# A change to a kernel

A Trainium2 kernel in raw Bass. Each change is traced through the code before it is run; then its result is given, and at the end why.

## The inputs

From the reference program:

~~~python
D_MODEL = 1024
BATCH = 1
SEQ = 512
DEPTH = 1
HEAD_DIM = 64
SSD_HEADS = 16
SSD_GROUPS = 2
SSD_STATE = 128
SSD_CONV = 4
SSD_CHUNK = 128
SSD_WIDTH = SSD_HEADS * HEAD_DIM
SSD_BC_WIDTH = SSD_GROUPS * SSD_STATE
SSD_XBC_WIDTH = SSD_WIDTH + 2 * SSD_BC_WIDTH
FOX_HEADS = 16
FOX_WIDTH = FOX_HEADS * HEAD_DIM
Q_BLOCK = 128
MIX_WIDTH = SSD_WIDTH + FOX_WIDTH
D_FF = 2816
FFN_CONV = 3
NORM_EPS = 1e-6
Z_END = SSD_WIDTH
XBC_END = Z_END + SSD_XBC_WIDTH
DT_END = XBC_END + SSD_HEADS
Q_END = DT_END + FOX_WIDTH
K_END = Q_END + FOX_WIDTH
V_END = K_END + FOX_WIDTH
IN_COLS = V_END + FOX_HEADS
PLE_DIM = 256
EPS = 1e-6
RET_HEADS = 4
RET_DK = 128
RET_DV = 128
RET_CHUNK = 128
SWA_HEADS = 8
SWA_KV_HEADS = 2
SWA_GROUP = SWA_HEADS // SWA_KV_HEADS
SWA_HD = 64
WINDOW = 128
N_GROUPS = 4
EXPERTS_PER_GROUP = 8
N_EXPERTS = N_GROUPS * EXPERTS_PER_GROUP
EXPERT_FF = 256
TOP_K = 2
RET_QK = RET_HEADS * RET_DK
RET_V = RET_HEADS * RET_DV
SWA_Q = SWA_HEADS * SWA_HD
def setup_inputs(seed=0):
    out = dict(first_inputs(seed))
    for name, value in second_inputs(seed + 1).items():
        if name != "x":
            out[name + "_2"] = value
    return out
def setup_inputs(seed=0):
    import zlib
    import numpy as np
    out = dict(_drawn_inputs(seed))
    spreads = {}
    factors = {'fox_q_norm_w': 6.348,
     'fox_k_norm_w': 5.681,
     'ffn_conv_b': 2.714,
     'mix_norm_g_2': 3.065,
     'ret_gn_g_2': 5.331,
     'ret_gn_b_2': 5.211,
     'q_norm_g_2': 8.0,
     'k_norm_g_2': 6.74,
     'attn_sinks_2': 115.165,
     'ffn_norm_g_2': 2.806,
     'b_router_group_2': 18.085,
     'b_router_expert_2': 6.475,
     'ple_gate_norm_g_2': 38.424,
     'ple_norm_g_2': 125.081}
    for name, (base, spread) in spreads.items():
        noise = np.random.default_rng([zlib.crc32(name.encode()), seed]).standard_normal(out[name].shape)
        drawn = base * np.exp(spread * noise) if base else spread * noise
        out[name] = jnp.asarray(drawn.astype(out[name].dtype))
    for name, factor in factors.items():
        out[name] = (out[name] * factor).astype(out[name].dtype)
    return out
~~~

## The kernel

This version passes the check below. Parts that the changes do not touch are left out, as marked.

~~~python
from contextlib import ExitStack
import numpy as np
import concourse.bass as bass
from concourse import mybir
F32 = mybir.dt.float32
F32R = mybir.dt.float32r
BF16 = mybir.dt.bfloat16
I32 = mybir.dt.int32
ALU = mybir.AluOpType
ACT = mybir.ActivationFunctionType
AX = mybir.AxisListType
P = 128
S = 512
T = S // P
D = 1024
DC = D // P
# ... lines 17 to 25 left out
NG, EG = 4, 8
NE = NG * EG
EF = 256
CAP = 64
MAIN = NE // 2
OVER = 2 * S // CAP // 2
TILES = MAIN + OVER
RING = 8
RB_SLOT = 76
RB_WHICH = RB_SLOT + CAP
RB_TILE = RB_WHICH + 2 * 2 * S // P
RB_THR = RB_TILE + 2 * TILES
RB_PART = RB_THR + 7
NRB = RB_PART + 1
NOROW = 4096
# ... lines 41 to 53 left out
FIRST, UNITS = {}, {}
# ... lines 55 to 59 left out
MOE_AT = FIRST["moe"]
XU = MAIN * PIECES
def nth_split(u):
    return u if u < MOE_AT + XU else u - XU
# ... lines 64 to 81 left out
    def wait(self, n=None):
        self.eng.wait_ge(self.sem, self.n if n is None else n)
    def link(self, ins):
        self.mark(ins)
        self.wait()
def bass_two_blocks(nc, x, cst_d, rows_d, mats_d, bias_d, ident_d, identb_d, maskT_d, maskL_d, rb_d, tri_d,
                    pT_d, wstream, wexp, out):
    ctx = ExitStack()
    with ctx:
# ... lines 91 to 98 left out
        hi = at("hi", [P, RING, 512], F32R, 32)
        lo = at("lo", [P, RING, 512], F32R, 48)
        cst = at("cst", [P, NCST], F32, 64)
        ident = at("ident", [P, P], F32, 65.375)
# ... lines 103 to 183 left out
        t1 = at("t1", [P, 4, S], F32, A + 64)
# ... lines 185 to 189 left out
        slotO = at("slotO", [P, 2, 12, 512], F32, A + 44.25)
        Ye = at("Ye", [P, 2, D], F32, A)
        XT = [at(f"XT{i}", [P, DC, P], F32, A + 8 + 4 * i) for i in range(2)]
# ... lines 193 to 197 left out
        sidx = at("sidx", [P, 2, TILES], I32, A + 43)
# ... lines 199 to 201 left out
        hot = at("hot", [P, 2 * T, CAP], F32, A + 2)
        rowof = at("rowof", [P, 2 * T, 2, 2 * TILES], F32, A + 4)
        ovq = at("ovq", [P, 7, NE], F32, A + 7)
        tile1 = at("tile1", [P, 2 * T, 2 * TILES], F32, A + 12)
# ... lines 206 to 208 left out
        R = at("R", [P, 24, T, 36], F32, A + 64)
        pTl = at("pTl", [P, 2, S], F32R, A + 77.5)
        rb = at("rb", [P, NRB], F32, A + 81.5)
# ... lines 212 to 214 left out
        pTh = at("pTh", [P, 2, S], F32R, A + 87.5)
        ovw = at("ovw", [P, 5, NE], F32, A + 91.5)
        rq_w = at("rq_w", [P, 6, 2, T], F32, 66.9375)
# ... lines 218 to 227 left out
        ps = ctx.enter_context(nc.psum_tensor("ps", [P, 8, 512], F32))
# ... lines 229 to 232 left out
        hi_ready, lo_ready, unit_used = sem("hi_ready"), sem("lo_ready"), sem("unit_used")
        act_c, dve_c, pool_c = sem("act_c"), sem("dve_c"), sem("pool_c")
# ... lines 235 to 254 left out
        b2c, mats_loaded, rq_x, rk_tr, kz_ready, ry_mm, yr_t, yr_hi, yr_lo = [
# ... lines 256 to 262 left out
        lg_sb, lg_tr, xg_st, mb_ready, rk_mm, map_ready, map_mm, sidx_ready, x_tr, xt_d, xe_zero, o_full, o_mm = [
# ... lines 264 to 277 left out
        def col(name, i=0, n=1):
            c0 = COLS[name][0] + i
            return cst[:, c0:c0 + n]
        def col_at(name, i):
            return col(name, i) if isinstance(i, int) else cst[:, bass.ds(COLS[name][0] + i, 1)]
        def act_split(act, u, n=1):
            for i in range(u, u + n):
# ... lines 285 to 289 left out
                if i >= FIRST["pg0"]:
                    act.activation(hi[:, i % RING, :], raw[:, i % RING, :], ACT.Identity,
                                   scale=col("nple", i % 8)).then_inc(hi_ready, 1)
# ... lines 293 to 303 left out
        def mm3(pe, o, ah, al, bh, bl, start, stop):
            pe.matmul(o, al, bh, start=start, stop=False)
            pe.matmul(o, ah, bl, start=False, stop=False)
            return pe.matmul(o, ah, bh, start=False, stop=stop)
        def pe_tokens(pe, u, nk, s, Lh, Ll, k0=0, ready=None, first=True, last=True, free=None):
            for c in range(nk):
                if ready is not None:
                    pe.wait_ge(ready[0], ready[1] + c + 1)
                pe.wait_ge(lo_ready, nth_split(u + c) + 1)
                w = (u + c) % RING
                for t in range(T):
                    if free is not None and c == 0 and free[1] + t + 1 > 0:
                        pe.wait_ge(free[0], free[1] + t + 1)
                    mm = mm3(pe, ps[:, 4 * s + t, :], Lh[:, k0 + c, t * P:(t + 1) * P], Ll[:, k0 + c, t * P:(t + 1) * P],
                             hi[:, w, :], lo[:, w, :], first and c == 0, last and c == nk - 1)
                mm.then_inc(unit_used, 1)
# ... lines 320 to 343 left out
        def act_norm(act, n, xnb, wname, HTh=HTh, between=lambda: None):
# ... lines 345 to 353 left out
            for c in range(DC):
                act.wait_ge(n_tr, DC * n + c + 1)
                act.activation(HTh[:, c, :], ps[:, c, :], ACT.Identity,
                               scale=col(wname, c)).then_inc(n_hi, 1)
# ... lines 358 to 391 left out
        def dve_add_norm(dve, ch, n, xnb, wname, name, s_):
            for t in range(T):
                if t < T - 1:
                    dve.wait_ge(tok_out, 3 * (n - 1) + t + 1)
                else:
                    dve.wait_ge(unit_used, FIRST[name] + UNITS[name])
# ... lines 398 to 417 left out
        def idle_turns(pe, bank, n):
            for i in range(n):
                pe.transpose(ps[:, bank, i % 4 * P:(i % 4 + 1) * P], ident[:, :], ident[:, :])
# ... lines 421 to 457 left out
        def PE_B2(pe):
# ... lines 459 to 462 left out
            pe.wait_ge(b2c, 4)
            pe_tokens(pe, U["rv"], 8, 0, HTh, HTl)
            pe.wait_ge(b2c, 8)
            pe_features(pe, U["rg"], 8, 1, HTh, HTl)
            pe.wait_ge(b2c, 12)
# ... lines 468 to 471 left out
            for h in range(RH):
                pe.wait_ge(b2c, 13 + h)
# ... lines 474 to 501 left out
            for i in range(4):
                pe.wait_ge(lo_ready, U["skv"] + i + 1)
                w = (U["skv"] + i) % RING
                for t in range(T):
                    if i == 0:
                        pe.wait_ge(b2c, 17 + t)
# ... lines 508 to 512 left out
                mm.then_inc(unit_used, 1)
            def gates0(u0, u1):
                for i in range(u0, u1):
                    u = U["gr0"] + i
                    pe.wait_ge(lo_ready, u + 1)
# ... lines 518 to 520 left out
                    mm.then_inc(unit_used, 1)
            pe.wait_ge(yr_t, RH)
            gates0(0, 5)
            pe.wait_ge(b2c, 24)
# ... lines 525 to 572 left out
            def gates(u0, u1):
                for i in range(u0, u1):
                    u = U["gr1"] + i
                    pe.wait_ge(lo_ready, u + 1)
                    for j in range(4):
                        if i % 8 == 0:
                            pe.wait_ge(b2c, 25 + i // 2 + j)
                        mm = mm3(pe, ps[:, 4 + j, :], hi[:, u % RING, j * P:(j + 1) * P], lo[:, u % RING, j * P:(j + 1) * P],
                                 HTh[:, i % 8, :], HTl[:, i % 8, :], i % 8 == 0, i % 8 == 7)
                    mm.then_inc(unit_used, 1)
# ... lines 583 to 598 left out
            for b in range(2):
                if b:
                    pe.wait_ge(m_r, 4)
                else:
                    pe.wait_ge(b2c, 36)
# ... lines 604 to 612 left out
        def ACT_B2(act, w, ch):
            U = FIRST
            act_add_norm(act, 2, xn2, "nmix2")
            def copy(dst, src, name, func=ACT.Copy, after=()):
                def piece():
                    act.wait_ge(unit_used, FIRST[name] + UNITS[name])
                    for s_, v_ in after:
                        act.wait_ge(s_, v_)
                    act.activation(dst, src, func).then_inc(b2c, 1)
# ... lines 622 to 631 left out
            for h in range(RH):
                act.wait_ge(yr_t, h + 1)
                act.activation(yrh[:, h, :], ryt[:, h, :], ACT.Copy).then_inc(yr_hi, 1)
# ... lines 635 to 638 left out
            for c in range(4):
                act.wait_ge(s_tr, c + 1)
                act.activation(sqT[:, c, :], ps[:, c, :], ACT.Identity, scale=small[:, 19:20]).then_inc(qT_done, 1)
            def weights(h):
# ... lines 643 to 648 left out
                act.activation(sfst[:, 3, b_, :], sfst[:, 1, b_, :], ACT.Exp, bias=col("sink", h)).then_inc(fx_exp, 1)
            def transposed(h):
# ... lines 651 to 653 left out
                act.activation(sPT[h % 2][:, 0:512], ps[:, 2, :], ACT.Copy).then_inc(fx_pA, 1)
            def output(p):
                act.wait_ge(fx_pv, H1 // 2 + p + 1)
                act.activation(ysh[:, p, :], ps[:, 2, :], ACT.Copy).then_inc(fx_hi, 1)
# ... lines 658 to 683 left out
            for b in range(2):
                w.upto((U["so1"], U["mo0"])[b] + 4)
                for j in range(4):
                    act.wait_ge(m_t, 4 * b + j + 1)
                    act.activation(MTh[:, 4 * b + j, :], t1[:, j, :], ACT.Copy).then_inc(mix_hi, 1)
# ... lines 689 to 691 left out
        def DVE_B2(dve, w, ch):
# ... lines 693 to 701 left out
            def rqx_h(h):
                def piece():
                    dve.wait_ge(b2c, h + 1)
# ... lines 705 to 710 left out
            for c in range(T - 1):
                dve.wait_ge(rk_tr, c + 1)
                dve.tensor_tensor(per_chunk(kz[:, c, :]), per_chunk(ps[:, c, :]),
                                  col("zeta", 0, RH).unsqueeze(2).broadcast_to([P, RH, P]), ALU.mult).then_inc(kz_ready, 1)
# ... lines 715 to 737 left out
            dve.tensor_scalar(rrs[:, :].unsqueeze(2), rmv[:, :, 1:2], EPS, None, ALU.add).then_inc(rvar, 1)
# ... lines 739 to 746 left out
            for h in range(RH):
                dve.wait_ge(mix_tr, DC + h + 1)
                ch.link(dve.tensor_scalar(ryt[:, h, :], ps[:, 4 + h, :], col("gng", h), col("gnb", h), ALU.mult, ALU.add))
                dve.wait_ge(b2c, 13 + h)
                dve.tensor_tensor(ryt[:, h, :], ryt[:, h, :], rg[:, h, :], ALU.mult).then_inc(yr_t, 1)
            for t in range(T):
                dve.wait_ge(b2c, 17 + t)
# ... lines 754 to 759 left out
            for t in range(T):
                dve.wait_ge(b2c, 21 + t)
# ... lines 762 to 782 left out
            for g in range(SKV):
                dve.wait_ge(s_tr, 5 + g)
                dve.tensor_scalar(skT[:, g, :], ps[:, g, :], col("skw"), None, ALU.mult).then_inc(kT_done, 1)
# ... lines 786 to 851 left out
            def merge(b, then1, then2):
                for j in range(4):
                    dve.wait_ge(unit_used, U[f"ro{b}"] + 4)
                    if b:
                        dve.wait_ge(mix_lo, 2 * DC + 4)
                    dve.wait_ge(b2c, 36)
                    dve.tensor_tensor(t1[:, j, :], ps[:, j, :], gr[:, 4 * b + j, :], ALU.mult).then_inc(m_r, 1)
                w.upto(then1)
                for j in range(4):
                    dve.wait_ge(unit_used, U[f"so{b}"] + 4)
                    dve.wait_ge(b2c, 40)
# ... lines 863 to 867 left out
                    dve.tensor_tensor(t1[:, j, :], t1[:, j, :], t2[:, j, :], ALU.add).then_inc(m_t, 1)
# ... lines 869 to 873 left out
            def residual2(name, s_, b):
                def make(t):
                    def piece():
                        dve.wait_ge(unit_used, FIRST[name] + UNITS[name])
# ... lines 878 to 888 left out
            dve.tensor_tensor(pTl[:, :, :], pTf[:, :, :], pTh[:, :, :].bitcast(F32), ALU.subtract).then_inc(p_lo, 1)
            w.upto(U["ple0"] + 2)
            DVE_MOE(dve, w, ch)
        def POOL_B2(pool):
# ... lines 893 to 899 left out
            for i, (h0, n) in enumerate(((0, 8), (8, 2))):
                pool.wait_ge(qk_ss, 2 + i)
                pool.tensor_tensor(sst[:, 2, :, h0:h0 + n], sst[:, 1, :, h0:h0 + n],
                                   small[:, 48:49].unsqueeze(2).broadcast_to([P, T, n]), ALU.pow).then_inc(rpow, 1)
            POOL_MOE(pool)
        def PE_MOE(pe):
            U = FIRST
            pe_add_norm(pe, 3, xn3, 7)
            for u in range(2):
                pe.wait_ge(lo_ready, U["wr"] + u + 1)
                w = (U["wr"] + u) % RING
                for j in range(4):
                    c = 4 * u + j
                    pe.wait_ge(ht_lo, 24 + c + 1)
                    mm = mm3(pe, ps[:, 0, :], hi[:, w, j * P:(j + 1) * P], lo[:, w, j * P:(j + 1) * P],
                             HTh[:, c, :], HTl[:, c, :], c == 0, c == DC - 1)
                mm.then_inc(unit_used, 1)
            pe.wait_ge(lg_sb, 1)
            for t in range(T):
                tr = pe.transpose(ps[:, 1, t * 36:(t + 1) * 36], LgT[:, t * P:(t + 1) * P], ident[0:36, 0:36])
            tr.then_inc(lg_tr, 1)
            pe.wait_ge(ht_lo, 32)
            pe.wait_ge(p_lo, 1)
            pe_tokens(pe, U["ple0"], 2, 1, pTh, pTl)
            pe.wait_ge(mb_ready, 1)
            pe.wait_ge(route_loaded, 32)
            for t in range(T + 1):
                for t_ in range(min(t, T - 1) + 1):
# ... lines 928 to 942 stand in the diff
                    pe.wait_ge(xt_d, 2 * n)
                for c in range(DC):
                    tr = pe.transpose(ps[:, c // 4, c % 4 * P:(c % 4 + 1) * P], XE[:, n % 2, c * P:(c + 1) * P], ident[:, :])
# ... lines 946 to 952 stand in the diff
                if n >= 2:
                    pe.wait_ge(e_h, n - 1)
                if j >= MAIN:
                    pe.wait_ge(o_full, 32 * (j - MAIN + 1))
                for c in range(DC):
                    if c == 4:
                        pe.wait_ge(xt_d, 2 * n + 2)
                    if j < MAIN and c % 2 == 0:
                        pe.wait_ge(raw_full[(j * PIECES + c // 2) % RING], 16 * ((MOE_AT + j * PIECES + c // 2) // RING + 1))
                    for e in range(2):
                        mm = pe.matmul(ps[CAP * e:CAP * e + CAP, 2 + n % 2, :], XT[n % 2][:, c, CAP * e:CAP * e + CAP],
                                       W[:, e, c, :], start=c == 0, stop=c == DC - 1)
                    if j < MAIN and c % 2 == 1:
                        mm.then_inc(unit_used, 1)
                if j >= MAIN:
                    mm.then_inc(o_mm, 1)
            def down(n):
                j, W = ORDER[n], expert_slot(n)
                pe.wait_ge(e_hT, n + 1)
                if j < MAIN:
# ... lines 973 to 975 left out
                    pe.wait_ge(ye_b, n)
                for hf in range(2):
                    for c in range(2):
                        for e in range(2):
                            mm = pe.matmul(ps[CAP * e:CAP * e + CAP, 6 + hf, :], hT[:, c * P + CAP * e:c * P + CAP * e + CAP],
                                           W[:, e, 8 + 2 * hf + c, :], start=c == 0, stop=c == 1)
                    mm.then_inc(dn_mm, 1)
            for n in range(TILES):
                gate_up(n)
                if n:
# ... lines 986 to 991 stand in the diff
                for j in range(2):
                    tr = pe.transpose(ps[:, 4, j * P:(j + 1) * P], hid[:, j * P:(j + 1) * P], ident[:, :])
                tr.then_inc(e_tr, 1)
                if n + 2 < TILES:
                    turn(n + 2)
            down(TILES - 1)
            PE_PLE(pe)
        def expert_slot(n):
            return slots[ORDER[n] % 2] if ORDER[n] < MAIN else slotO
        def PE_PLE(pe):
            U = FIRST
            def turn(t):
# ... lines 1004 to 1006 left out
                for c in range(DC):
                    tr = pe.transpose(ps[:, 4 + t % 2 * 2 + c // 4, c % 4 * P:(c % 4 + 1) * P], xn4[:, t, c * P:(c + 1) * P],
                                      ident[:, :])
                    if c == DC - 1 or (t == 0 and c == 3):
                        tr.then_inc(n_tr, 1)
            def gate(b, t, c0, c1, n0=0, n1=512, bank=None):
                bank = 4 * b + t if bank is None else bank
                for c in range(c0, c1):
                    u = U[f"pg{b}"] + c
                    if t == 0:
                        pe.wait_ge(lo_ready, nth_split(u) + 1)
                    tt = slice(t * P, (t + 1) * P)
                    mm = mm3(pe, ps[:, bank, n0:n1], HT4h[:, c, tt], HT4l[:, c, tt], hi[:, u % RING, n0:n1],
                             lo[:, u % RING, n0:n1], c == 0, c == DC - 1)
                    if b == 0 and t == T - 1:
                        mm.then_inc(unit_used, 1)
                if b and c1 == DC:
                    mm.then_inc(tok_out, 1)
            pe.wait_ge(ye_a, TILES)
            pe.wait_ge(ye_b, TILES)
# ... lines 1027 to 1044 left out
        def ACT_MOE(act, w, ch):
            act.wait_ge(x_res, 17)
            act.wait_ge(p_loaded, 16)
            act.activation(pTh[:, :, :], pTf[:, :, :], ACT.Copy).then_inc(p_hi, 1)
            w.upto(FIRST["ple0"] + 2)
            act_add_norm(act, 3, xn3, "nffn2")
            w.upto(MOE_AT)
            act.wait_ge(unit_used, FIRST["wr"] + 2)
            act.activation(XE[:, :, :].rearrange("p a (c n) -> p (a c) n", n=P), ident[:, :].unsqueeze(1).broadcast_to([P, 2 * DC, P]),
                           ACT.Copy, scale=0.0).then_inc(xe_zero, 1)
            act.wait_ge(r_d, 2)
            act.activation(R[:, 2, :, 0:4], R[:, 1, :, 0:4], ACT.Exp).then_inc(r_e, 1)
            def embedding(b):
                act.wait_ge(unit_used, FIRST[f"ple{b}"] + 2)
                for t in range(T):
                    act.activation(ple[:, t, b * 512:(b + 1) * 512], ps[:, 4 + t, :], ACT.Copy).then_inc(b2c, 1)
            embedding(0)
            act.wait_ge(r_d, 3)
            act.activation(R[:, 10, :, 0:1], R[:, 9, :, 0:1], ACT.Exp).then_inc(r_e, 1)
            embedding(1)
            act.wait_ge(b2c, 48)
            act.wait_ge(xg_st, 16 * T)
            for t in range(T):
# ... lines 1068 to 1079 stand in the diff
                    act.wait_ge(ye_st[n % 2], 16 * (n // 2))
                act.activation(Ye[:, n % 2, 0:512], ps[:, 6, :], ACT.Copy).then_inc(ye_a, 1)
            for n in range(TILES):
                j = ORDER[n]
                if j < MAIN:
                    act.wait_ge(unit_used, MOE_AT + (j + 1) * PIECES)
                else:
                    act.wait_ge(o_mm, j - MAIN + 1)
                if n:
                    act.wait_ge(e_h, n)
                act.activation(esg[:, :], ps[:, 2 + n % 2, 0:EF], ACT.Silu).then_inc(e_sg, 1)
# ... lines 1091 to 1094 left out
            store(TILES - 1)
            w.upto(FIRST["pg0"] + 8)
            ACT_PLE(act, w)
        def ACT_PLE(act, w):
# ... lines 1099 to 1102 left out
            def high(t, half=None):
                b, h0, h1 = 4 + t % 2 * 2, half or 0, 2 if half is None else half + 1
                act.wait_ge(n_tr, 4 * DC + (t + 2 if half is None else half + 1))
                act.activation(HT4h[:, 4 * h0:4 * h1, t * P:(t + 1) * P],
                               ps[:, b + h0:b + h1, :].rearrange("p b (c r) -> p (b c) r", c=4), ACT.Copy).then_inc(n_hi, 1)
# ... lines 1108 to 1116 left out
            for b in range(2):
                for t in range(T):
# ... lines 1119 to 1121 left out
                    else:
                        act.wait_ge(unit_used, U["pg0"] + 8)
# ... lines 1124 to 1129 left out
        def DVE_MOE(dve, w, ch):
# ... lines 1131 to 1133 left out
            dve.wait_ge(unit_used, U["wr"] + 2)
# ... lines 1135 to 1139 left out
            dve.tensor_tensor(L, ps[:, 1, 0:4 * 36].rearrange("p (t n) -> p t n", t=T),
                              rb[:, 0:36].unsqueeze(1).broadcast_to([P, T, 36]), ALU.add).then_inc(r_d, 1)
            dve.wait_ge(r_d, 1)
            def first_of(v, n, k0, idx0=36):
# ... lines 1144 to 1149 left out
                ch.link(dve.tensor_tensor(oh, oh, R[:, k0 + 2, :, 0:1].broadcast_to([P, T, n]), ALU.is_equal))
                return m, oh
            gmax, g1 = first_of(L[:, :, 0:4], 4, 11)
            dve.tensor_tensor(R[:, 1, :, 0:4], L[:, :, 0:4], gmax.broadcast_to([P, T, 4]), ALU.subtract).then_inc(r_d, 1)
            pg = R[:, 3, :, 0:32].rearrange("p t (g e) -> p t g e", g=NG)
            ch.link(dve.tensor_tensor(pg, L[:, :, 4:36].rearrange("p t (g e) -> p t g e", g=NG),
                                      g1.unsqueeze(3).broadcast_to([P, T, NG, EG]), ALU.mult))
            E = R[:, 4, :, 0:8]
            ch.link(dve.tensor_reduce(E, R[:, 3, :, 0:32].rearrange("p t (g e) -> p t e g", g=NG), AX.X, ALU.add))
            m1, o1 = first_of(E, 8, 14)
            E2 = R[:, 5, :, 0:8]
            ch.link(dve.scalar_tensor_tensor(E2, o1, NEG, E, ALU.mult, ALU.add))
            m2, o2 = first_of(E2, 8, 17)
            O = (R[:, 20, :, 0:NE], R[:, 21, :, 0:NE])
            for k_, o in enumerate((o1, o2)):
                ins = dve.tensor_tensor(O[k_].rearrange("p t (g e) -> p t g e", g=NG),
                                        o.unsqueeze(2).broadcast_to([P, T, NG, EG]),
                                        g1.unsqueeze(3).broadcast_to([P, T, NG, EG]), ALU.mult)
            ch.link(ins)
            dve.tensor_tensor(Mb[:, :, :], O[0], O[1], ALU.add).then_inc(mb_ready, 1)
            dve.tensor_tensor(R[:, 9, :, 0:1], m2, m1, ALU.subtract).then_inc(r_d, 1)
            rk, bs, ex, qq, fl, sl = [rq_w[:, i, :, :].unsqueeze(3) for i in range(6)]
            both = [P, 2, T, NE]
            def of_expert(dst, v):
# ... lines 1174 to 1191 stand in the diff
            ch.link(dve.tensor_reduce(pairs(3), rkq[:, :, :], AX.X, ALU.add))
            ch.link(dve.scalar_tensor_tensor(bs, bs, NE - 1.0, qq, ALU.add, ALU.add))
            ch.link(dve.tensor_tensor(bs, bs, ex, ALU.subtract))
# ... lines 1195 to 1213 stand in the diff
            ch.link(dve.scalar_tensor_tensor(R[:, 6, :, 1:2], R[:, 10, :, 0:1], 1.0, R[:, 6, :, 0:1], ALU.add, ALU.mult))
            W1, W2 = Wt[:, :, 2:3], Wt[:, :, 3:4]
            ch.link(dve.reciprocal(W1, R[:, 6, :, 1:2]))
            ch.link(dve.tensor_tensor(W2, W1, R[:, 10, :, 0:1], ALU.mult))
            ch.link(dve.tensor_tensor(eow[:, :, :], rb[:, 44:44 + 2 * OVER].unsqueeze(2).broadcast_to([P, 2 * OVER, NE]),
                                      inc.unsqueeze(1).broadcast_to([P, 2 * OVER, NE]), ALU.is_ge))
# ... lines 1220 to 1231 stand in the diff
                    dve.wait_ge(ye_st[n % 2], 16 * (n // 2))
                dve.tensor_copy(Ye[:, n % 2, 512:1024], ps[:, 7, :]).then_inc(ye_b, 1)
            for n in range(TILES):
                dve.wait_ge(e_sg, n + 1)
                if n:
                    dve.wait_ge(e_tr, n)
                dve.tensor_tensor(hid[:, :], esg[:, :], ps[:, 2 + n % 2, EF:2 * EF], ALU.mult).then_inc(e_h, 1)
# ... lines 1239 to 1244 stand in the diff
                    dve.wait_ge(dn_mm, n * 2)
                dve.tensor_copy(hT[:, :], ps[:, 4, 0:EF]).then_inc(e_hT, 1)
                if n + 2 < TILES:
                    xt(n + 2)
                if n == 2:
                    dve.wait_ge(b2c, 56)
                    ch.link(dve.tensor_tensor(small[:, 32:36], small[:, 24:32:2], small[:, 25:32:2], ALU.add))
                    dve.tensor_scalar(small[:, 36:40], small[:, 32:36], 1.0 / D, EPS, ALU.mult, ALU.add).then_inc(ys_ms, 1)
            w.n = U["pg0"]
            w.upto(U["pg0"] + 4)
            store(TILES - 1)
# ... lines 1256 to 1265 left out
            def low(t, half=None):
                b, h0, h1 = 4 + t % 2 * 2, half or 0, 2 if half is None else half + 1
                dve.wait_ge(n_hi, 4 * DC + (t + 2 if half is None else half + 1))
                tt = slice(t * P, (t + 1) * P)
                dve.tensor_tensor(HT4l[:, 4 * h0:4 * h1, tt], ps[:, b + h0:b + h1, :].rearrange("p b (c r) -> p (b c) r", c=4),
                                  HT4h[:, 4 * h0:4 * h1, tt].bitcast(F32), ALU.subtract).then_inc(ht_lo, 1)
# ... lines 1272 to 1309 left out
        def POOL_MOE(pool):
            pool.wait_ge(m_s, 8)
            pool.dma_start(pTf[:, :, :], pT_d).then_inc(p_loaded, 16)
            pool.dma_start(rb[:, :], rb_d).then_inc(route_loaded, 16)
            pool.dma_start(tri[:, :, :], tri_d).then_inc(route_loaded, 16)
            pool_norm(pool, 3)
            for t in range(T):
                pool.wait_ge(n_xn, XN(3) + t + 1 + t // (T - 1))
                pool.dma_start(xg_d[t * P:(t + 1) * P, :], xn3[:, t, :]).then_inc(xg_st, 16)
            pool.wait_ge(xe_zero, 1)
            pool.wait_ge(xg_st, 16 * T)
            pool.wait_ge(sidx_ready, 1)
            def gather(n):
                pool.indirect_dma_start(XE[:, n % 2, :], None, xg_d,
                                        bass.IndirectOffsetOnAxis(ap=sidx[:, 0, ORDER[n]:ORDER[n] + 1], axis=0),
                                        bounds_check=S - 1, oob_is_err=False).then_inc(xe_full[n % 2], 16)
            def scatter(n):
                pool.wait_ge(ye_a, n + 1)
                pool.wait_ge(ye_b, n + 1)
                pool.indirect_dma_start(ye_d, bass.IndirectOffsetOnAxis(ap=sidx[:, 1, ORDER[n]:ORDER[n] + 1], axis=0),
                                        Ye[:, n % 2, :], None, bounds_check=2 * S - 1, oob_is_err=False
                                        ).then_inc(ye_st[n % 2], 16)
            def overflow(k):
                for e in range(2):
                    pool.indirect_dma_start(slotO[:, e, :, :].rearrange("p c n -> p (c n)"), None,
                                            wexp.rearrange("e p n -> (e p) n"),
                                            bass.IndirectOffsetOnAxis(ap=oidx[:, OVER * e + k:OVER * e + k + 1], axis=0),
                                            bounds_check=NE * P - 1, oob_is_err=False).then_inc(o_full, 16)
# ... lines 1338 to 1344 stand in the diff
                    pool.tensor_tensor(small[:, 40:44], small[:, 36:40], small[:, 48:52], ALU.pow).then_inc(ys_rs, 1)
                if n + 3 < TILES:
                    pool.wait_ge(x_tr, 2 * n + 4)
                    gather(n + 3)
                if n:
                    scatter(n - 1)
                if n % 3 == 0:
# ... lines 1352 to 1359 stand in the diff
            scatter(TILES - 1)
            pool_norm(pool, 4)
        @block.sync
        def _(sp):
            for t in range(T):
                sp.dma_start(X[:, t, :], x[t * P:(t + 1) * P, :]).then_inc(x_loaded[t], 16)
            for c in range(RING):
                sp.dma_start(raw[:, c, :], wstream[c]).then_inc(raw_full[c], 16)
            def reload(u0, n=RING):
                for u in range(u0, u0 + n):
                    if u - RING >= MOE_AT:
                        sp.wait_ge(unit_used, u + 1 - RING)
                    else:
                        sp.wait_ge(lo_ready, u + 1 - RING)
                    sp.dma_start(raw[:, u % RING, :], wstream[u if u < MOE_AT else u - XU]).then_inc(raw_full[u % RING], 16)
            rounds = MOE_AT // RING
            with sp.Fori(1, rounds) as i:
                for c in range(RING):
                    sp.wait_ge(lo_ready, i * RING + (c + 1 - RING))
                    sp.dma_start(raw[:, c, :], wstream[bass.ds(i * RING + c, 1)].rearrange("a p n -> (a p) n")
                                 ).then_inc(raw_full[c], 16)
            reload(rounds * RING, MOE_AT - rounds * RING)
            both = wexp.rearrange("(e m) p n -> m p e n", e=2)
            def gate_up(j):
                if j == 0:
                    sp.wait_ge(m_s, 8)
                    sp.wait_ge(lo_ready, MOE_AT - PIECES)
                elif j == 1:
                    sp.wait_ge(unit_used, MOE_AT)
                    sp.wait_ge(xe_full[0], 16)
                for i in range(PIECES):
                    if j >= 2:
                        sp.wait_ge(unit_used, MOE_AT + (j - 2) * PIECES + i + 1)
# ... lines 1393 to 1407 left out
            sp.wait_ge(unit_used, MOE_AT + XU)
            reload(FIRST["pg0"], RING)
            for i in range(2):
                sp.wait_ge(ye_st[i], 16 * (TILES // 2))
# ... lines 1412 to 1416 left out
            for u in range(FIRST["pg1"], NU):
                sp.wait_ge(lo_ready, nth_split(u - RING) + 1)
# ... lines 1419 to 1427 left out
        def _(pe):
# ... lines 1429 to 1434 left out
            for u in range(2):
                pe.wait_ge(lo_ready, U["dtf"] + u + 1)
# ... lines 1437 to 1441 left out
                mm.then_inc(unit_used, 1)
# ... lines 1443 to 1572 left out
            for b in range(1, 6):
                pe_tokens(pe, U["qqkkvv"[b] + str(b % 2)], 8, (b + 1) % 2, HTh, HTl,
                          free=(mix_lo, 4) if b == 1 else (qkv_copied, 4 * (b - 2)))
# ... lines 1576 to 1700 left out
        def _(act):
# ... lines 1702 to 1713 left out
            def conv_x(b, m):
                def piece():
                    kk = 4 * b + m
                    act.wait_ge(unit_used, U[f"xbc{b}"] + 8)
                    if kk >= 4:
                        act.wait_ge(xbc_ready, kk - 3)
                    act.activation(acc[:, m, :], ps[:, 4 * (b % 2) + m, :], ACT.Identity,
                                   scale=col("cw", 4 * kk + 3), bias=col("cb", kk)).then_inc(cvA, 1)
# ... lines 1722 to 1724 left out
            def silu_z(b, t):
                def piece():
                    act.wait_ge(unit_used, U[f"z{b}"] + 8)
# ... lines 1728 to 1730 left out
            def gates_exp():
                act.wait_ge(dtf_v, 2)
                act.activation(rows[:, 2, :], rows[:, 1, :], ACT.Exp).then_inc(dtf_e, 1)
                act.activation(small[:, 16:17], col("alog"), ACT.Exp).then_inc(dtf_e, 1)
# ... lines 1735 to 1737 left out
            def gates_decay():
                act.wait_ge(dtf_cs, 5)
                for c in range(T):
                    end = rows[0:32, 2, c * P + P - 1:c * P + P]
                    act.activation(rows[0:32, 5, c * P:(c + 1) * P], rows[0:32, 2, c * P:(c + 1) * P], ACT.Exp,
                                   bias=end, scale=-1.0).then_inc(dte_a, 1)
# ... lines 1744 to 1752 left out
            def tokens_x(m):
# ... lines 1754 to 1760 left out
                act.activation(dst, src, ACT.Copy).then_inc(xs_ready, 1)
# ... lines 1762 to 1770 left out
            def decay_exp(h):
                ch.wait(below[h])
                act.activation(SC[:, h % 4, :], SC[:, h % 4, :], ACT.Exp, scale=-1.0).then_inc(dcy, 1)
# ... lines 1774 to 1811 left out
            for c in range(DC):
                act.wait_ge(mix_tr, c + 1)
                act.activation(MIXh0[:, c, :], ps[:, c % 4, :], ACT.Identity, scale=col("nssd", c)).then_inc(mix_hi, 1)
            def copy_qkv(b, t):
                def piece():
                    act.wait_ge(unit_used, U["qqkkvv"[b] + str(b % 2)] + 8)
                    if b == 0 and t == 0:
                        act.wait_ge(mix_tr, 8)
                    act.activation((q, k, v)[b // 2][:, t, (b % 2) * 512:(b % 2 + 1) * 512], ps[:, 4 * ((b + 1) % 2) + t, :],
                                   ACT.Copy).then_inc(qkv_copied, 1)
# ... lines 1822 to 1828 left out
            act.activation(qst[:, :, :, :], qst3[:, :, :, :], ACT.Exp, scale=-0.5).then_inc(qk_ln, 1)
# ... lines 1830 to 1833 left out
            for c in range(DC):
                act.wait_ge(qk_tr, 2 * c + 2)
                act.activation(qT[:, c, :], ps[:, c % 4, :], ACT.Identity, scale=small[:, 18:19]).then_inc(qT_done, 1)
# ... lines 1837 to 1846 left out
            def transposed(h):
# ... lines 1848 to 1850 left out
                act.activation(PT[h % 2][:, 0:512], ps[:, 4, :], ACT.Copy).then_inc(fx_pA, 1)
                act.wait_ge(fx_t6, h + 1)
                act.activation(PT[h % 2][:, 1024:1280], ps[:, 6, 0:256], ACT.Copy).then_inc(fx_p6, 1)
            def output(p):
                act.wait_ge(fx_pv, p + 1)
                act.activation(M1[:, p, :], ps[:, 7, :], ACT.Copy).then_inc(fx_hi, 1)
# ... lines 1857 to 1869 left out
            for c in range(DC):
# ... lines 1871 to 1874 left out
                act.activation(MIXh1[:, c, :], M1[:, c, :], ACT.Copy).then_inc(mix_hi, 1)
# ... lines 1876 to 1881 left out
            def split8(u0):
                for c in range(RING):
                    sl = (U["up0"] + c) % RING
                    act.wait_ge(raw_full[sl], (u0 + c - sl) * 2 + 16)
                    act.wait_ge(unit_used, u0 + (c - RING + 1))
                    act.activation(hi[:, sl, :], raw[:, sl, :], ACT.Copy).then_inc(hi_ready, 1)
# ... lines 1888 to 1892 left out
            def post_f(b, s_, pump):
                act.wait_ge(unit_used, b * 8 + (U["up0"] + 8))
# ... lines 1895 to 2415 left out
def _arrays(inputs):
# ... lines 2417 to 2426 left out
    rb = np.zeros((P, NRB), np.float32)
# ... lines 2428 to 2467 left out
~~~

## The check

Each version is built for the chip and then run in the instruction-level simulator with its race detector on. The run must end, and the outputs must be finite and agree with the reference within bounds. A version can fail by a data race, a semaphore race, a deadlock, NaN or inf, wrong values, a read of memory that it has not written, or a refusal by the build. The simulator fills memory that was never written with NaN and refuses most reads of bytes that still belong to an earlier tile. The race detector takes semaphore waits and drains, with what follows from them, as order. Queue order serves between TensorE's matmuls and transposes, except in the row-tile case below; on another engine it does not order a compute instruction's write after an earlier compute instruction's read, whatever the distance. It also counts as data races, when nothing orders them, two engines on one PSUM bank and 32-partition quadrant, reads included; two matmuls from different row tiles of one tiling mode into one bank and quadrant; and two Pool instructions in which different Q7 cores both read or both write the same 16 partitions, the cores being counted from each operand's start partition. A wait on an engine's compute instruction covers its earlier compute instructions. Most reads of SBUF or PSUM bytes last written under another tensor's name are refused, padding included.

## Change 1, to the kernel above

~~~diff
--- before.py
+++ after.py
@@ -928,15 +928,38 @@
                     mm = pe.matmul(ps[:, 1, t * NE:(t + 1) * NE], tri[:, 0 if t_ == t else 1, :], Mb[:, t_, :],
                                    start=t_ == 0, stop=t_ == min(t, T - 1))
             mm.then_inc(rk_mm, 1)
-            pe_tokens(pe, U["ple1"], 2, 1, pTh, pTl, free=(b2c, 40))
-            for a in range(2):
+            def embed(c, t0, t1):
+                u = U["ple1"] + c
+                pe.wait_ge(lo_ready, nth_split(u) + 1)
+                for t in range(t0, t1):
+                    if c == 0:
+                        pe.wait_ge(b2c, 40 + t + 1)
+                    tt = slice(t * P, (t + 1) * P)
+                    mm = mm3(pe, ps[:, 4 + t, :], pTh[:, c, tt], pTl[:, c, tt], hi[:, u % RING, :], lo[:, u % RING, :],
+                             c == 0, c == 1)
+                if t1 == T:
+                    mm.then_inc(unit_used, 1)
+            def map_main(a):
                 pe.wait_ge(map_ready, a + 1)
                 for i in range(2 * T):
                     for e in range(2):
-                        mm = pe.matmul(ps[CAP * e:CAP * e + CAP, 2 + a, 0:TILES], hot[:, i, :],
-                                       rowof[:, i, a, TILES * e:TILES * e + TILES], start=i == 0, stop=i == 2 * T - 1)
+                        mm = pe.matmul(ps[CAP * e:CAP * e + CAP, 2 + a, 0:MAIN], hot[:, i, :],
+                                       rowof[:, i, a, TILES * e:TILES * e + MAIN], start=i == 0, stop=i == 2 * T - 1)
                 mm.then_inc(map_mm, 1)
-            idle_turns(pe, 0, 29)
+            def map_over():
+                pe.wait_ge(map_ready, 4)
+                for i in range(2 * T):
+                    for e in range(2):
+                        mm = pe.matmul(ps[CAP * e:CAP * e + CAP, 3, 64:64 + 2 * OVER].rearrange("p (a n) -> p a n", a=2),
+                                       hot[:, i, :], rowof[:, i, :, TILES * e + MAIN:TILES * e + TILES],
+                                       start=i == 0, stop=i == 2 * T - 1)
+                mm.then_inc(map_mm, 1)
+            embed(0, 0, 2)
+            map_main(0)
+            embed(0, 2, T)
+            map_main(1)
+            embed(1, 0, T)
+            idle_turns(pe, 0, 6)
             def turn(n):
                 pe.wait_ge(xe_full[n % 2], 16 * (n // 2 + 1))
                 if n:
@@ -946,7 +969,7 @@
                     if c % 4 == 3:
                         tr.then_inc(x_tr, 1)
             turn(0)
-            pe.wait_ge(b2c, 48)
+            map_over()
             def gate_up(n):
                 j, W = ORDER[n], expert_slot(n)
                 pe.wait_ge(xt_d, 2 * n + 1)
@@ -986,6 +1009,7 @@
                     down(n - 1)
                 else:
                     turn(1)
+                    pe.wait_ge(b2c, 48)
                 pe.wait_ge(e_h, n + 1)
                 if n:
                     pe.wait_ge(e_hT, n)
@@ -1068,12 +1092,6 @@
                 for b in range(2):
                     act.activation(slotO[:, 0, 2 * t + b, :], ple[:, t, b * 512:(b + 1) * 512], ACT.Square,
                                    accum_out=small[:, 24 + 2 * t + b:25 + 2 * t + b]).then_inc(b2c, 1)
-            act.wait_ge(unit_used, MOE_AT)
-            act.wait_ge(sidx_ready, 3)
-            for part in (slotO[:, 0, 8:12, :], slotO[:, 1, :, :]):
-                part = part.rearrange("p c (a n) -> p (c a) n", n=P)
-                ins = act.activation(part, ident[:, :].unsqueeze(1).broadcast_to([P, part.shape[1], P]), ACT.Copy, scale=0.0)
-                ins.then_inc(b2c, 1)
             def store(n):
                 act.wait_ge(dn_mm, n * 2 + 1)
                 if n >= 2:
@@ -1174,18 +1192,35 @@
                 ch.link(dve.tensor_tensor(R[:, 17:19, :, 0:NE], R[:, 20:22, :, 0:NE], v.broadcast_to(both), ALU.mult))
                 ch.link(dve.tensor_reduce(dst, R[:, 17:19, :, 0:NE], AX.X, ALU.add))
             cnt, ov, inc, base, one = [ovw[:, i, :] for i in range(5)]
+            def pairs(i):
+                return rq_w[:, i, :, :].rearrange("p k t -> p (k t)").unsqueeze(2)
+            def count(at_, n):
+                return rb[:, at_:at_ + n].unsqueeze(1).broadcast_to([P, 2 * T, n])
+            halves = [P, 2 * T, 2, MAIN]
+            which = rb[:, RB_WHICH:RB_TILE].rearrange("p (i a) -> p i a", a=2)
+            def by_half(v):
+                return v.rearrange("p i (e n) -> p i e n", e=2)
+            def main_rows(a):
+                return dve.tensor_tensor(by_half(rowof[:, :, a, :])[:, :, :, 0:MAIN],
+                                         R[:, 20:22, :, 0:NE].rearrange("p k t (e n) -> p (k t) e n", e=2),
+                                         which[:, :, a:a + 1].unsqueeze(3).broadcast_to(halves), ALU.mult)
+            def slots_of(i):
+                return dve.tensor_tensor(hot[:, :, :], count(RB_SLOT, CAP), pairs(i).broadcast_to([P, 2 * T, CAP]), ALU.is_equal)
             ch.link(dve.memset(one, 1.0))
-            of_expert(ex, rb[:, 44:76].unsqueeze(1).unsqueeze(1))
+            main_rows(0)
             dve.wait_ge(rk_mm, 1)
+            of_expert(rk, ps[:, 1, 0:T * NE].rearrange("p (t e) -> p t e", t=T).unsqueeze(1))
+            slots_of(0).then_inc(map_ready, 1)
+            main_rows(1).then_inc(map_ready, 1)
             ch.link(dve.tensor_tensor(ovq[:, :, :], ps[:, 1, T * NE:(T + 1) * NE].unsqueeze(1).broadcast_to([P, 7, NE]),
                                       rb[:, RB_THR:RB_THR + 7].unsqueeze(2).broadcast_to([P, 7, NE]), ALU.is_gt))
             ch.link(dve.tensor_reduce(ov.unsqueeze(2), ovq[:, :, :].rearrange("p q e -> p e q"), AX.X, ALU.add))
+            dve.wait_ge(map_mm, 1)
+            dve.tensor_scalar(sidx[:, 0, 0:MAIN], ps[:, 2, 0:MAIN], float(NOROW), None, ALU.add).then_inc(sidx_ready, 1)
             ch.link(dve.tensor_tensor_scan(inc, one, ov, 0.0, ALU.mult, ALU.add))
             ch.link(dve.tensor_tensor(base, inc, ov, ALU.subtract))
-            of_expert(rk, ps[:, 1, 0:T * NE].rearrange("p (t e) -> p t e", t=T).unsqueeze(1))
+            of_expert(ex, rb[:, 44:76].unsqueeze(1).unsqueeze(1))
             of_expert(bs, base.unsqueeze(1).unsqueeze(1))
-            def pairs(i):
-                return rq_w[:, i, :, :].rearrange("p k t -> p (k t)").unsqueeze(2)
             ch.mark(dve.tensor_scalar(fl, rk, float(CAP), None, ALU.is_ge))
             ch.link(dve.tensor_tensor(rkq[:, :, :], pairs(0).broadcast_to([P, 2 * T, 7]),
                                       rb[:, RB_THR:RB_THR + 7].unsqueeze(1).broadcast_to([P, 2 * T, 7]), ALU.is_ge))
@@ -1195,19 +1230,25 @@
             ch.link(dve.tensor_tensor(bs, bs, fl, ALU.mult))
             ch.mark(dve.tensor_tensor(bs, bs, ex, ALU.add))
             ch.link(dve.scalar_tensor_tensor(sl, qq, -float(CAP), rk, ALU.mult, ALU.add))
-            def count(at_, n):
-                return rb[:, at_:at_ + n].unsqueeze(1).broadcast_to([P, 2 * T, n])
-            dve.tensor_tensor(hot[:, :, :], count(RB_SLOT, CAP), pairs(5).broadcast_to([P, 2 * T, CAP]), ALU.is_equal)
-            ch.link(dve.tensor_tensor(tile1[:, :, :], count(RB_TILE, 2 * TILES),
-                                      pairs(1).broadcast_to([P, 2 * T, 2 * TILES]), ALU.is_equal))
-            which = rb[:, RB_WHICH:RB_TILE].rearrange("p (i a) -> p i a", a=2)
+            dve.wait_ge(map_mm, 2)
+            dve.tensor_scalar(sidx[:, 1, 0:MAIN], ps[:, 3, 0:MAIN], float(NOROW), None, ALU.add).then_inc(sidx_ready, 1)
+            slots_of(5)
+            over = [P, 2 * T, 2, OVER]
+            tile_ = by_half(tile1[:, :, 0:2 * OVER])
+            ch.link(dve.tensor_tensor(tile_, rb[:, RB_TILE:RB_THR].rearrange("p (e n) -> p e n", e=2)[:, :, MAIN:TILES]
+                                      .unsqueeze(1).broadcast_to(over), pairs(1).unsqueeze(3).broadcast_to(over), ALU.is_equal))
             for a in range(2):
-                dve.tensor_tensor(rowof[:, :, a, :], tile1[:, :, :],
-                                  which[:, :, a:a + 1].broadcast_to([P, 2 * T, 2 * TILES]), ALU.mult).then_inc(map_ready, 1)
-            dve.wait_ge(map_mm, 1)
-            dve.tensor_scalar(sidx[:, 0, :], ps[:, 2, 0:TILES], float(NOROW), None, ALU.add).then_inc(sidx_ready, 1)
-            dve.wait_ge(map_mm, 2)
-            dve.tensor_scalar(sidx[:, 1, :], ps[:, 3, 0:TILES], float(NOROW), None, ALU.add).then_inc(sidx_ready, 1)
+                dve.tensor_tensor(by_half(rowof[:, :, a, :])[:, :, :, MAIN:TILES], tile_,
+                                  which[:, :, a:a + 1].unsqueeze(3).broadcast_to(over), ALU.mult).then_inc(map_ready, 1)
+            def xt(n):
+                for b in range(2):
+                    dve.wait_ge(x_tr, 2 * n + b + 1)
+                    dve.tensor_tensor(XT[n % 2][:, 4 * b:4 * b + 4, :], ps[:, b, :].rearrange("p (c r) -> p c r", c=4),
+                                      col("nffn2", 4 * b, 4).unsqueeze(2).broadcast_to([P, 4, P]), ALU.mult).then_inc(xt_d, 1)
+            xt(0)
+            dve.wait_ge(map_mm, 3)
+            dve.tensor_scalar(sidx[:, :, MAIN:TILES], ps[:, 3, 64:64 + 2 * OVER].rearrange("p (a n) -> p a n", a=2),
+                              float(NOROW), None, ALU.add).then_inc(sidx_ready, 1)
             dve.wait_ge(r_e, 1)
             ch.link(dve.tensor_reduce(R[:, 6, :, 0:1], R[:, 2, :, 0:4], AX.X, ALU.add))
             dve.wait_ge(r_e, 2)
@@ -1220,12 +1261,8 @@
             ch.link(dve.tensor_reduce(eoc[:, :].unsqueeze(2), eow[:, :, :], AX.X, ALU.add))
             dve.tensor_scalar(oidx[:, :], eoc[:, :], float(P), rb[:, RB_PART:RB_PART + 1], ALU.mult, ALU.add
                               ).then_inc(sidx_ready, 1)
-            def xt(n):
-                for b in range(2):
-                    dve.wait_ge(x_tr, 2 * n + b + 1)
-                    dve.tensor_tensor(XT[n % 2][:, 4 * b:4 * b + 4, :], ps[:, b, :].rearrange("p (c r) -> p c r", c=4),
-                                      col("nffn2", 4 * b, 4).unsqueeze(2).broadcast_to([P, 4, P]), ALU.mult).then_inc(xt_d, 1)
-            xt(0)
+            dve.wait_ge(xg_st, 16 * T)
+            dve.memset(slotO[:, 0, 8:12, :], 0.0).then_inc(xe_zero, 1)
             def store(n):
                 dve.wait_ge(dn_mm, n * 2 + 2)
                 if n >= 2:
@@ -1239,6 +1276,7 @@
                 if n:
                     store(n - 1)
                 else:
+                    dve.wait_ge(sidx_ready, 4)
                     xt(1)
                 dve.wait_ge(e_tr, n + 1)
                 if n:
@@ -1338,7 +1376,11 @@
             gather(0)
             gather(1)
             pool.wait_ge(x_tr, 2)
+            pool.wait_ge(sidx_ready, 3)
             gather(2)
+            pool.wait_ge(sidx_ready, 4)
+            pool.wait_ge(unit_used, MOE_AT)
+            pool.memset(slotO[:, 1, :, :], 0.0).then_inc(xe_zero, 1)
             for n in range(TILES):
                 if n == 4:
                     pool.wait_ge(ys_ms, 1 + 1)
@@ -1352,8 +1394,8 @@
                     if n:
                         pool.wait_ge(dn_mm, 2 * n)
                     else:
-                        pool.wait_ge(sidx_ready, 3)
-                        pool.wait_ge(b2c, 58)
+                        pool.wait_ge(xe_zero, 3)
+                        pool.wait_ge(b2c, 56)
                     overflow(n // 3)
             pool.wait_ge(dn_mm, 2 * (TILES - 2))
             pool.dma_start(prow[:, :], rows_d).then_inc(prow_loaded, 16)
~~~

### Trace

1. The diff, in order.
 - PE rank part: `pe_tokens(ple1)` becomes `embed` pieces (banks 4-7). The two map passes become `map_main(0/1)` (banks 2 and 3, 16 columns) and `map_over` (bank 3, columns 64-79). Idle turns drop from 29 to 6.
 - `pe.wait_ge(b2c, 48)` moves to after `turn(1)`.
 - ACT loses its two zero fills of `slotO` (b2c 57, 58).
 - DVE: reordered routing with `main_rows`, `slots_of`, map_ready 1-4 and sidx_ready 1-4. `xt(0)` is earlier, a memset of `slotO[:,0,8:12]` is added, and there is a wait before `xt(1)`.
 - Pool: waits on sidx_ready 3 and 4 and unit_used, a memset of `slotO[:,1]`, and overflow waits on xe_zero 3 and b2c 56.

2. Constants: MAIN=16, OVER=8, TILES=24, CAP=64. RB_SLOT=76, RB_WHICH=140, RB_TILE=156, RB_THR=204. `which` holds 16 values = (8,2). `by_half(rowof[:,:,a,:])` is [P,8,2,24]. The R view "(k t) e n" has k stride 144 = 4*36, so it merges to [P,8,2,16]. The tile view rb[156:204] is (2,24), cut to [2,8]. All shapes agree, and the engine operands start at partition 0.

3. Values: do main rows still match? Formerly hot compared slots with sl = rk - 64*qq and tile1 compared bs. For rk<64, qq=0 and the tile is the expert's. Now `slots_of(0)` compares rk itself, so rk>=64 matches none of the 64 slots. `main_rows` uses the one-hot experts e*16+n, in columns 24e+n. A miss sums to 0, and + NOROW gives 4096, out of bounds as before. Overflow uses sl and bs against columns 16..23 of each half. Equivalent.

4. First map on DVE: `main_rows(0)` has no increment; does `map_main(0)` see it? `slots_of(0).then_inc(map_ready,1)` follows on DVE, and a wait on it covers earlier instructions. R[20:22] was linked before Mb. `main_rows(0)` now precedes `dve.wait_ge(rk_mm,1)`. Its bytes are A+4..A+7, and DVE had already waited for `unit_used ... wr+2`, so PE's reads for the router are over. Mb, LgT and tri have unseen addresses, but the printed list runs in ascending addresses, with hot, rowof, ovq and tile1 at A+2, A+4, A+7 and A+12.

5. Does a second write of `hot` race PE? `slots_of(5)` comes after `dve.wait_ge(map_mm, 2)`, when both main maps are done. The overflow columns of rowof are written after that too. PE reads them after map_ready 4, which is 1+1+2 increments. Closed.

6. PSUM bank 3: DVE reads ps[:,3,0:16] for sidx_ready 2, and `map_over` then writes columns 64-79 of that bank. A collision? map_ready 3 and 4 are incremented after that read on DVE, and PE waits for 4. The start flag clears the bank's bits, but the main group is finished. `gate_up(0)` writes bank 2; DVE's read of it precedes map_ready 4. `gate_up(1)` writes bank 3 after xt_d 3, from `xt(1)`, behind DVE's read for sidx_ready 3. Column tiles e=0 and e=1 cover different quadrants. The Trainium skill's PSUM page keeps groups in different quadrants of a bank independent.

7. Bank 1: DVE reads rank and total; `turn(0)` overwrites the bank. `turn(0)` needs xe_full[0], so gather(0), so sidx_ready 1, which is incremented after the linked ovq read. Ordered.

8. Banks 4-7: embed waits b2c 41..44 for t=0..3, the same as free=(b2c,40). unit_used rises only in `if t1 == T`: once for c=0, once for c=1. The accumulation groups sit in banks apart from the maps. With b2c 48 moved, `gate_up(0)` and `turn(1)` touch banks 2, 0 and 1. The first write to bank 4 is the `hid` transpose, after the moved wait. Closed.

9. Deadlock? PE: embed(0,0,2) needs ACT's embedding(0) and lo_ready. Formerly all of ple1 preceded both maps while DVE waited map_mm 1, so no low split can be newly stuck behind it. DVE needs map_mm 1 after map_ready 1; map_mm 2 after map_ready 2; then it gives map_ready 4 and runs xt(0), which needs turn(0). Gathers 0 and 1 need sidx_ready 1 only. `map_over` follows turn(0) and needs map_ready 4, given before xt(0). After xt(0), DVE waits map_mm 3 and gives sidx_ready 3. Pool's x_tr 2, sidx_ready 3, gather(2), sidx_ready 4 are all reached. No cycle: sidx_ready 4 needs r_e 2 and nothing later from Pool.

10. Which sidx columns do gathers 0 and 1 read? ORDER is left out. overflow(n//3) runs at n = 0, 3, ..., 21 and, for n above 0, waits dn_mm 2n, so overflow tiles fit positions 2, 5, ..., 23 and positions 0 and 1 are main. gather(2) waits sidx_ready 3. The writes of other sidx columns are disjoint bytes from the columns gathered.

11. Early xt(0): XT[0] is A+8..A+12, between ovq's end (A+7.875) and tile1 (A+12). XT[1] is A+12..A+16 and covers tile1. Its last DVE read is before map_ready 4, which PE consumes before map_mm 3, which DVE waits on. The scratch after tile1, in left-out lines, is covered by `dve.wait_ge(sidx_ready, 4)`. Ye covers hot and rowof; its writers wait dn_mm, after `map_over` in PE order.

12. DVE memset: slotO[:,0,8:12] is A+60.25..A+68.25, overlapping R[0..7]. The last DVE reads of R[6] and W2's inputs precede the links on eow and eoc, so the write is ordered. ACT's reads and writes of R[1] and R[2] lie behind r_e. xn3's DMA is covered by xg_st 64. PE's earlier reads are covered by map_mm 3. ACT's squares write only pieces 0..7.

13. Pool memset: slotO[:,1] is A+68.25..A+92.25, over R[7..23], pTl, rb, pTh and ovw. sidx_ready 4 is the last DVE reader of rb (`oidx`) and follows all of R and ovw. unit_used MOE_AT follows the last embed, so pTh and pTl are free. ACT's R[9] and R[10] are behind r_e 2. Is anything here read again under its old name? The printed DVE code after oidx uses small, esg, hid and Ye only. GpSimd may write SBUF.

14. xe_zero now has three producers. Can Pool's early `wait_ge(xe_zero, 1)` be met by another? DVE's increment needs xt(0), turn(0), gather(0), all after that wait; Pool's own comes later too. Wait 3 needs all three. No ambiguity.

15. b2c now ends this part at 56 (48 + 8 squares). The printed waits are 56 on DVE and 56 on Pool. Any later b2c wait would be in left-out lines and cannot be judged. overflow(0) writes slotO after the squares and both memsets, so all its bytes are written.

16. SP: `gate_up(1)` waits xe_full[0], now earlier in routing. Slot addresses are left out. A 48 KiB slot does not fit between XT's end (A+16) and sidx (A+43), and slotO itself occupies A+44.25 upward, so nothing printed puts a main slot over the routing scratch.

17. Weighing: no fault stands. The riskiest access is `pool.memset(slotO[:, 1, :, :], 0.0)`, over live routing tables; `pool.wait_ge(sidx_ready, 4)` with `pool.wait_ge(unit_used, MOE_AT)` closes it. The bank 3 reuse closes at `pe.wait_ge(map_ready, 4)`. Remaining doubt lies in left-out addresses and b2c waits. A pass is forecast.

Verdict before the run: it passes the check (chance of passing: 81 in 100).

### Result

The version passed the check. It also gave the right result on a Trainium2 chip.

## Why change 1 passed

A near version failed with a data race:

~~~text
RaceCondition: Single-core race (core 0)
WRITE(XT1_156) without proper synchronization with prior op READ(eoc_172) which is DVE instruction #1317, but this WRITE is only synchronized with DVE instructions through #1316.
Prior Instruction I-12184 : DVE TensorScalarPtr wait:S[dve_c]>=191 out=[dt.int32@oidx_163_set:[[16, 128], [1, 16]]] in=[dt.float32@eoc_172_set:[[16, 128], [1, 16]], 128, dt.float32@rb_175_set+211:[[212, 128], [1, 1]]] op0=AluOpType.mult reverse0=False op1=AluOpType.add reverse1=False apply_transpose=False is_tensor_scalar_addr=False is_scalar_tensor_tensor=False is_tensor_tensor_scan=False negate_second_output=False  update:S[sidx_ready]++1
[cut]
~~~

From that version to this one:

~~~diff
--- before.py
+++ after.py
@@ -1277,4 +1277,5 @@
                     store(n - 1)
                 else:
+                    dve.wait_ge(sidx_ready, 4)
                     xt(1)
                 dve.wait_ge(e_tr, n + 1)
~~~

The easiest break was `xt(1)`, which writes XT1 where routing scratch had been. The near run names the pair: WRITE(XT1_156) against READ(eoc_172) by the DVE instruction that writes `oidx`, with DVE synchronized only through #1316 while that read is #1317. The checker's stated rule decides it: outside TensorE, queue order does not order a compute instruction's write after an earlier compute instruction's read.

In the earlier kernel `xt(0)` stood after `oidx`. PE's `turn(1)` runs `pe.wait_ge(xt_d, 2 * n)`, and xt_d 2 comes from `xt(0)`, so x_tr 3 reached `xt(1)` carrying the finished `oidx` read. Change 1 moves `xt(0)` before `oidx`, so that path no longer covers it.

The one differing line, `dve.wait_ge(sidx_ready, 4)`, restores the order. The four increments are main sidx row 0, main row 1, the overflow columns, then `oidx`; count 4 is therefore the completion of the very instruction that reads eoc. `xt(0)` needs no such wait against the printed scratch: XT0 spans A+8 to A+12, between ovq's end at A+7.875 and tile1 at A+12.

The trace in hindsight. The forecast was right. Step 11 decided it: it closes the scratch after tile1 with the `sidx_ready` wait, though it could not name eoc, whose address is left out.

Step 4, "the printed list runs in ascending addresses", is false: slotO at A+44.25 is followed by Ye at A, and sidx at A+43 by hot at A+2. Step 13, DVE after oidx "uses small, esg, hid and Ye only", is false: it also uses ps, XT and hT, and zeroes `slotO[:, 0, 8:12, :]`; `low` uses HT4h and HT4l. Step 2, "the engine operands start at partition 0", is false: with e = 1 the map matmuls write `ps[CAP * e:CAP * e + CAP, ...]` from partition 64. None of these changes the outcome.

Steps 4, 10, 15 and 16 rested on left-out addresses, ORDER and b2c waits. The pass settles those doubts for the checker; the chip result was right as well.

To carry over. When a write is moved ahead of scratch reads on VectorE, check whether a later write over that scratch relied on the moved write's semaphore chain, and whether a wait on the last reader's own increment replaces it.
